# Relative-bias tables staged through a DRAM row table and expanded by DMAs on the scalar queue, with the indexer's start condition adjusted

A Trainium2 kernel in Tile, reviewed for correctness before it was run.

## The reference

~~~python
import math
import jax, jax.numpy as jnp
from jax import lax
import numpy as np
D_MODEL = 2048
BATCH = 1
SEQ = 512
DEPTH = 1
MEM_LEN = 256
A_HEADS = 6
A_HEAD_DIM = 128
A_KV_RANK = 256
IDX_HEADS = 16
IDX_DIM = 64
TOPK_MAX = 256
Q_BLOCK = 128
B_HEADS = 12
B_KV_HEADS = 2
B_HEAD_DIM = 64
WINDOW = 128
BAND_BLOCK = 128
C_HEADS = 4
C_HEAD_DIM = 128
NUM_BUCKETS = 32
MAX_DISTANCE = 128
EPS = 1e-6
A_WIDTH = A_HEADS * A_HEAD_DIM
B_WIDTH = B_HEADS * B_HEAD_DIM
B_KV_WIDTH = B_KV_HEADS * B_HEAD_DIM
C_WIDTH = C_HEADS * C_HEAD_DIM
N_BRANCH = 3
IN_SIZES = (A_WIDTH, A_KV_RANK, IDX_HEADS * IDX_DIM, IDX_DIM, IDX_HEADS, A_WIDTH,
            B_WIDTH, B_KV_WIDTH, B_KV_WIDTH, B_WIDTH,
            C_WIDTH, C_WIDTH,
            N_BRANCH * D_MODEL)
IN_COLS = sum(IN_SIZES)
kernel_name = "hybrid_dsa_swa_memory_gated"
def rmsnorm(x, g):
    xf = x.astype(jnp.float32)
    y = xf * lax.rsqrt(jnp.mean(xf * xf, axis=-1, keepdims=True) + EPS)
    return (y * g.astype(jnp.float32)).astype(x.dtype)
def layernorm(x, g, b):
    xf = x.astype(jnp.float32)
    mu = jnp.mean(xf, axis=-1, keepdims=True)
    var = jnp.mean(jnp.square(xf - mu), axis=-1, keepdims=True)
    y = (xf - mu) * lax.rsqrt(var + EPS)
    return (y * g.astype(jnp.float32) + b.astype(jnp.float32)).astype(x.dtype)
def split_cols(y, sizes):
    cuts = np.cumsum(np.array(sizes))[:-1].tolist()
    return jnp.split(y, cuts, axis=-1)
def t5_bucket(dist):
    n = jnp.maximum(dist, 0)
    max_exact = NUM_BUCKETS // 2
    nf = jnp.maximum(n, 1).astype(jnp.float32)
    large = max_exact + (jnp.log(nf / max_exact) / math.log(MAX_DISTANCE / max_exact)
                         * (NUM_BUCKETS - max_exact)).astype(jnp.int32)
    large = jnp.minimum(large, NUM_BUCKETS - 1)
    return jnp.where(n < max_exact, n, large)
def dsa_attention(q, k, v, iq, ik, iw, bias_tab, topk):
    bsz, seq, nh, dh = q.shape
    nb = seq // Q_BLOCK
    key_pos = jnp.arange(seq, dtype=jnp.int32)
    def to_blocks(t):
        return jnp.moveaxis(t.reshape((bsz, nb, Q_BLOCK) + t.shape[2:]), 1, 0)
    def block_fn(args):
        qb, iqb, iwb, t0 = args
        tpos = t0 + jnp.arange(Q_BLOCK, dtype=jnp.int32)
        rel = jax.nn.relu(jnp.einsum('bthd,bsd->bths', iqb, ik))
        score = jnp.einsum('bths,bth->bts', rel, iwb).astype(jnp.float32)
        causal = key_pos[None, :] <= tpos[:, None]
        score = jnp.where(causal[None], score, -jnp.inf)
        _, idx = lax.top_k(score, topk)
        kg = jax.vmap(lambda kk, ii: kk[ii])(k, idx)
        vg = jax.vmap(lambda vv, ii: vv[ii])(v, idx)
        logits = jnp.einsum('bthd,btkhd->bthk', qb, kg).astype(jnp.float32) * (dh ** -0.5)
        dist = tpos[None, :, None] - idx
        bias = jnp.transpose(bias_tab[t5_bucket(dist)], (0, 1, 3, 2)).astype(jnp.float32)
        logits = jnp.where((dist >= 0)[:, :, None, :], logits + bias, -jnp.inf)
        p = jax.nn.softmax(logits, axis=-1).astype(vg.dtype)
        return jnp.einsum('bthk,btkhd->bthd', p, vg)
    t0s = jnp.arange(nb, dtype=jnp.int32) * Q_BLOCK
    out = lax.map(block_fn, (to_blocks(q), to_blocks(iq), to_blocks(iw), t0s))
    return jnp.moveaxis(out, 0, 1).reshape(bsz, seq, nh * dh)
def sliding_window_attention(q, k, v, sinks, bias_tab):
    bsz, seq, hq, dh = q.shape
    hkv = k.shape[2]
    g = hq // hkv
    blk = BAND_BLOCK
    nb = seq // blk
    qb = q.reshape(bsz, nb, blk, hkv, g, dh)
    def band(t):
        tb = t.reshape(bsz, nb, blk, hkv, dh)
        prev = jnp.concatenate([jnp.zeros_like(tb[:, :1]), tb[:, :-1]], axis=1)
        return jnp.concatenate([prev, tb], axis=2)
    kband, vband = band(k), band(v)
    logits = jnp.einsum('bnqhgd,bnkhd->bnhgqk', qb, kband).astype(jnp.float32) * (dh ** -0.5)
    qi = jnp.arange(blk, dtype=jnp.int32)[:, None]
    kj = jnp.arange(2 * blk, dtype=jnp.int32)[None, :]
    dist = blk + qi - kj
    bias = jnp.transpose(bias_tab[t5_bucket(dist)], (2, 0, 1)).reshape(hkv, g, blk, 2 * blk)
    key_pos = jnp.arange(nb, dtype=jnp.int32)[:, None, None] * blk + kj[None] - blk
    valid = (dist >= 0) & (dist < WINDOW) & (key_pos >= 0)
    logits = jnp.where(valid[None, :, None, None], logits + bias.astype(jnp.float32), -jnp.inf)
    sink = jnp.broadcast_to(sinks.astype(jnp.float32).reshape(hkv, g, 1, 1), logits.shape[:-1] + (1,))
    p = jax.nn.softmax(jnp.concatenate([logits, sink], axis=-1), axis=-1)[..., :-1]
    out = jnp.einsum('bnhgqk,bnkhd->bnqhgd', p.astype(v.dtype), vband)
    return out.reshape(bsz, seq, hq * dh)
def memory_attention(q, k, v):
    bsz, seq, nh, dh = q.shape
    logits = jnp.einsum('bthd,bmhd->bhtm', q, k).astype(jnp.float32) * (dh ** -0.5)
    p = jax.nn.softmax(logits, axis=-1).astype(v.dtype)
    return jnp.einsum('bhtm,bmhd->bthd', p, v).reshape(bsz, seq, nh * dh)
def setup_inputs(seed: int = 0) -> dict:
    key = jax.random.key(seed)
    ks = jax.random.split(key, 24)
    f32 = jnp.float32
    def w(k, shape, fan_in):
        return jax.random.normal(k, shape, f32) * (fan_in ** -0.5)
    def gain(k, shape):
        return 1.0 + 0.05 * jax.random.normal(k, shape, f32)
    return {
        "x": jax.random.normal(ks[0], (BATCH, SEQ, D_MODEL), f32),
        "mem": jax.random.normal(ks[1], (BATCH, MEM_LEN, D_MODEL), f32),
        "norm_g": gain(ks[2], (DEPTH, D_MODEL)),
        "w_in": w(ks[3], (DEPTH, D_MODEL, IN_COLS), D_MODEL),
        "kv_norm_g": gain(ks[4], (DEPTH, A_KV_RANK)),
        "w_kv_up": w(ks[5], (DEPTH, A_KV_RANK, 2 * A_WIDTH), A_KV_RANK),
        "idx_k_ln_g": gain(ks[6], (DEPTH, IDX_DIM)),
        "idx_k_ln_b": 0.02 * jax.random.normal(ks[7], (DEPTH, IDX_DIM), f32),
        "q_norm_a": gain(ks[8], (DEPTH, A_HEAD_DIM)),
        "k_norm_a": gain(ks[9], (DEPTH, A_HEAD_DIM)),
        "q_norm_b": gain(ks[10], (DEPTH, B_HEAD_DIM)),
        "k_norm_b": gain(ks[11], (DEPTH, B_HEAD_DIM)),
        "sinks_b": 0.5 * jax.random.normal(ks[12], (DEPTH, B_HEADS), f32),
        "mem_norm_g": gain(ks[13], (DEPTH, D_MODEL)),
        "w_mem_kv": w(ks[14], (DEPTH, D_MODEL, 2 * C_WIDTH), D_MODEL),
        "q_norm_c": gain(ks[15], (DEPTH, C_HEAD_DIM)),
        "k_norm_c": gain(ks[16], (DEPTH, C_HEAD_DIM)),
        "w_up_a": w(ks[17], (DEPTH, A_WIDTH, D_MODEL), A_WIDTH),
        "w_up_b": w(ks[18], (DEPTH, B_WIDTH, D_MODEL), B_WIDTH),
        "w_up_c": w(ks[19], (DEPTH, C_WIDTH, D_MODEL), C_WIDTH),
        "gate_bias": 0.02 * jax.random.normal(ks[20], (DEPTH, N_BRANCH * D_MODEL), f32),
        "w_o": w(ks[21], (DEPTH, D_MODEL, D_MODEL), D_MODEL),
        "rel_bias": 0.5 * jax.random.normal(ks[22], (NUM_BUCKETS, A_HEADS + B_HEADS), f32),
    }
def reference(x, mem, norm_g, w_in, kv_norm_g, w_kv_up, idx_k_ln_g, idx_k_ln_b,
              q_norm_a, k_norm_a, q_norm_b, k_norm_b, sinks_b, mem_norm_g, w_mem_kv,
              q_norm_c, k_norm_c, w_up_a, w_up_b, w_up_c, gate_bias, w_o, rel_bias):
    bsz, seq, _ = x.shape
    mlen = mem.shape[1]
    topk = min(TOPK_MAX, seq // 4)
    bias_a = rel_bias[:, :A_HEADS]
    bias_b = rel_bias[:, A_HEADS:]
    for l in range(DEPTH):
        h = rmsnorm(x, norm_g[l])
        (a_q, a_ckv, i_q, i_k, i_w, a_gate,
         b_q, b_k, b_v, b_gate,
         c_q, c_gate, mix_gate) = split_cols(h @ w_in[l], IN_SIZES)
        ckv = rmsnorm(a_ckv, kv_norm_g[l])
        a_k, a_v = jnp.split(ckv @ w_kv_up[l], 2, axis=-1)
        qa = rmsnorm(a_q.reshape(bsz, seq, A_HEADS, A_HEAD_DIM), q_norm_a[l])
        ka = rmsnorm(a_k.reshape(bsz, seq, A_HEADS, A_HEAD_DIM), k_norm_a[l])
        va = a_v.reshape(bsz, seq, A_HEADS, A_HEAD_DIM)
        iq = i_q.reshape(bsz, seq, IDX_HEADS, IDX_DIM)
        ik = layernorm(i_k, idx_k_ln_g[l], idx_k_ln_b[l])
        iw = i_w * (IDX_HEADS ** -0.5) * (IDX_DIM ** -0.5)
        oa = dsa_attention(qa, ka, va, iq, ik, iw, bias_a, topk) * jax.nn.silu(a_gate)
        qb = rmsnorm(b_q.reshape(bsz, seq, B_HEADS, B_HEAD_DIM), q_norm_b[l])
        kb = rmsnorm(b_k.reshape(bsz, seq, B_KV_HEADS, B_HEAD_DIM), k_norm_b[l])
        vb = b_v.reshape(bsz, seq, B_KV_HEADS, B_HEAD_DIM)
        ob = sliding_window_attention(qb, kb, vb, sinks_b[l], bias_b) * jax.nn.silu(b_gate)
        m_k, m_v = jnp.split(rmsnorm(mem, mem_norm_g[l]) @ w_mem_kv[l], 2, axis=-1)
        qc = rmsnorm(c_q.reshape(bsz, seq, C_HEADS, C_HEAD_DIM), q_norm_c[l])
        kc = rmsnorm(m_k.reshape(bsz, mlen, C_HEADS, C_HEAD_DIM), k_norm_c[l])
        vc = m_v.reshape(bsz, mlen, C_HEADS, C_HEAD_DIM)
        oc = memory_attention(qc, kc, vc) * jax.nn.silu(c_gate)
        g_a, g_b, g_c = jnp.split(jax.nn.sigmoid(mix_gate + gate_bias[l]), N_BRANCH, axis=-1)
        merged = g_a * (oa @ w_up_a[l]) + g_b * (ob @ w_up_b[l]) + g_c * (oc @ w_up_c[l])
        x = x + merged @ w_o[l]
    return x
_drawn_inputs = setup_inputs
def setup_inputs(seed=0):
    import zlib
    import numpy as np
    out = dict(_drawn_inputs(seed))
    spreads = {}
    factors = {'norm_g': 4.296,
     'kv_norm_g': 8.0,
     'idx_k_ln_g': 7.504,
     'idx_k_ln_b': 8.0,
     'q_norm_a': 8.0,
     'k_norm_a': 8.0,
     'q_norm_b': 8.0,
     'k_norm_b': 8.0,
     'sinks_b': 200.0,
     'mem_norm_g': 8.0,
     'q_norm_c': 8.0,
     'k_norm_c': 8.0,
     'gate_bias': 8.0}
    for name, (base, spread) in spreads.items():
        noise = np.random.default_rng([zlib.crc32(name.encode()), seed]).standard_normal(out[name].shape)
        drawn = base * np.exp(spread * noise) if base else spread * noise
        out[name] = __import__('jax').numpy.asarray(drawn.astype(out[name].dtype))
    for name, factor in factors.items():
        out[name] = (out[name] * factor).astype(out[name].dtype)
    return out
~~~

## The kernel before

This version passed the check below.

Parts that the change does not touch are left out, as marked.

~~~python
import math
from collections import deque
from contextlib import ExitStack
import numpy as np
import concourse.bass as bass
import concourse.tile as tile
from concourse import mybir
from concourse._compat import with_exitstack
F32 = mybir.dt.float32
F32R = mybir.dt.float32r
AF = mybir.ActivationFunctionType
ALU = mybir.AluOpType
AX = mybir.AxisListType
PSUM = bass.MemoryType.PSUM
DRAM = bass.MemoryType.DRAM
D, T, ML, KT = 2048, 512, 256, 16
EPS = 1e-6
NEG = -1e30
WG = 336
CUT = -2e38
GONE = -3e38
FUT = -1e38
HA, HB, HC, HI = 6, 12, 4, 16
TOPK = 128
O_AQ, O_CKV, O_IQ, O_IK, O_IW = 0, 768, 1024, 2048, 2112
O_AG, O_BQ, O_BK, O_BV, O_BG = 2128, 2896, 3664, 3792, 3920
O_CQ, O_CG, O_MIX = 4688, 5200, 5712
P_NG, P_MG, P_KVG, P_LNG, P_LNB = 0, 16, 32, 34, 35
P_QA, P_KA, P_QB, P_KB, P_QC, P_KC = 36, 37, 38, 39, 40, 41
P_SINK, P_GB = 42, 54
NP = 102
C_ID, C_CEN, C_CM, C_ONE, C_BLK, C_64, C_NH = 0, 128, 256, 384, 385, 387, 388
NC_ = 412
B_PERM = [h for i in range(6) for h in (i, 6 + i)]
LG = {"c0": 1, "c1": 2, "c2": 3, "c3": 1, "a0": 3, "a1": 1, "a2": 3, "a3": 3, "b0": 2, "b1": 1, "b2": 2, "b3": 2, "b4": 2, "kb0": 6, "kb1": 4, "kb2": 2, "kb3": 3, "kv0": 1, "kv1": 2, "kv2": 1, "kv3": 1, "m0": 6, "m1": 4, "m2": 3, "m3": 4, "m4": 7, "m5": 3, "l0": 5, "l1": 3, "l2": 3, "l3": 4, "r0": 1, "r1": 1, "r2": 1, "iq": 1, "limit": 3, "gapc": 5, "gapa": 6, "gapb": 6, "cb0": 1, "cb1": 1, "cb2": 1, "cb3": 1, "ol": 3, "s1": 9, "s2": 5, "s3": 5, "s4": 2, "nq0a": 3, "nq1a": 1, "pta": 1, "nq0b": 3, "nq1b": 1, "ptb": 1, "nq0c": 3, "nq1c": 1, "ptc": 1}
class Pump:
# ... lines 37 to 58 left out
    def drain(self):
        while self.bg or self.act or self.wait:
            self()
PRODS = [("A11", "B11", True), ("S2", "T2", True), ("S1", "T1", True), ("A12", "B21", False),
         ("S3", "T3", False), ("S4", "B22", False), ("A22", "T4", True)]
LA = 4
def _stream():
    mix = [("mix", j, d) for d in range(0, KT, 2) for j in range(3)]
    s = [("bkv",), mix.pop(0)] + [("iq", j) for j in range(4)] + [mix.pop(0)]
    for name, n in (("c", HC), ("a", HA), ("b", 6)):
        for h in range(n):
            s += [(name, h), mix.pop(0)]
# ... lines 71 to 73 left out
STREAM = _stream()
@with_exitstack
def hybrid_layer(ctx: ExitStack, tc: tile.TileContext, xT, memT, memR, w_g1, w_un, w_up, params, consts, rel1, onehot, out):
    nc = tc.nc
    ctx.enter_context(tc.manual_schedule())
    act, dve, pool_e, pe, sync = nc.scalar, nc.vector, nc.gpsimd, nc.tensor, nc.sync
    pump = Pump()
    done = {}
    def open_pool(name, side="left", space=None):
        st = ctx.enter_context(ExitStack())
        kw = {"space": space} if space is not None else {"side": side}
        return st.enter_context(tc.tile_pool(name=name, bufs=1, **kw)), st
    cst, _ = open_pool("cst")
    ps, _ = open_pool("ps", space=PSUM)
    dr, _ = open_pool("dr", space=DRAM)
    hp, _ = open_pool("hp")
    wp, _ = open_pool("wp")
    hx, hx_s = open_pool("hx")
    uid = [0]
    def nm(s):
        uid[0] += 1
        return f"{s}_{uid[0]}"
    def psum(tag, name="p"):
        return ps.tile([128, 512], F32, tag=tag, name=nm(name), bufs=2 if tag == "qk" else 1)
    room_ = {"sm": 1, "qk": 0, "pt": 0}
    def take(tag):
        while not room_[tag]:
            yield
        room_[tag] -= 1
        return psum(tag)
    def give(tag):
        room_[tag] += 1
    pc = cst.tile([128, NP], F32, name="pc")
    cc = cst.tile([128, NC_], F32, name="cc")
    ident = cc[:, C_ID:C_ID + 128]
    ones1 = cc[:, C_ONE:C_ONE + 1]
    blk2 = cc[:, C_BLK:C_BLK + 2]
    iwt = cst.tile([128, 4, HI], F32, name="iwt")
    hb = cst.tile([128, 48], F32, name="hb")
    gk = cst.tile([128, 3], F32, name="gk")
    nsink = cst.tile([128, HB], F32, name="nsink")
    hth = hp.tile([128, KT, T], F32R, name="hth")
    htl = hp.tile([128, KT, T], F32R, name="htl")
    hxt, hxf = {}, {}
    def hx_new(k, dt):
        (hxf if dt == F32 else hxt)[k] = hx.tile([128, 6, 256], dt, tag=f"hx{k}", bufs=1, name=nm("hx"))
    ra_d = dr.tile([HA, 128, 640], F32, name="ra_d")
    rb_d = dr.tile([HB, 128, 384], F32, name="rb_d")
    kv_d = dr.tile([HA, 128, 1024], F32, name="kv_d")
    bk_d = dr.tile([128, 1024], F32, name="bk_d")
    og_d = dr.tile([KT, 128, T], F32, name="og_d")
    th_d = dr.tile([48, 128, T], F32, name="th_d")
    def prm(c, n=1):
        return pc[:, c:c + n]
    at = {}
    split_src = []
    POS = {}
    def plan(i, f):
        at.setdefault(i, []).append(f)
    tiles_ = {}
    def dma_unit(key, src, tag, pool, bufs):
        def f():
            t = pool().tile([128, 1024], F32, tag=tag, bufs=bufs, name=nm("w" + tag))
            sync.dma_start(t[:, :src.shape[-1]], src)
            tiles_[key] = t
        return f
    def raw(key, src):
        return dma_unit(key, src, "raw", lambda: wp, 3)
    def stp(tag):
        return done["stp1" if tag in ("A11", "A21", "S1", "S2") else "stp2"]
    def w_sum(i, key, a, b, op, new=True):
        def f(h):
            if h == 0:
                tiles_[key] = stp(key[-1]).tile([128, 1024], F32, tag=key[-1], bufs=1, name=nm("w" + key[-1])) if new else tiles_[b]
            s = slice(512 * h, 512 * h + 512)
            pool_e.tensor_tensor(out=tiles_[key][:, s], in0=tiles_[a][:, s], in1=tiles_[b][:, s], op=op)
        for h in range(2):
            plan(i + h, lambda h=h: f(h))
    def src(key, a, b):
        return lambda: tiles_[key][:, a:b]
    def singles(name, units):
        for n, a in enumerate(units):
            POS[name, n] = i = len(split_src)
            w = a.shape[-1] // 2
            if i:
                plan(i - 8, raw((name, n), a))
            split_src.extend([src((name, n), 0, w), src((name, n), w, 2 * w)])
    def pairs(name, units, i0):
        for n in range(len(units) // 4):
            POS[name, n] = i = len(split_src)
            key = lambda a: (name, n, a)
            def pos(x, first):
# ... lines 166 to 174 left out
            for a, _, _ in PRODS:
                split_src.extend([src(key(a), 0, 512), src(key(a), 512, 1024)])
    un = [w_un[k] for k in range(w_un.shape[0])]
    singles("g1", [w_g1[k] for k in range(8)])
    singles("mem", un[:16])
# ... lines 180 to 186 left out
    NH = len(split_src)
# ... lines 188 to 190 left out
    POOL_LO = ()
    def split(i):
        if i >= NH:
            return
        s = split_src[i]()
        w = s.shape[-1]
        h = wp.tile([128, 512], F32R, tag="wh", bufs=6, name=nm("wh"))
        l = wp.tile([128, 512], F32R, tag="wl", bufs=6, name=nm("wl"))
# ... lines 199 to 207 left out
    def next_hb():
# ... lines 209 to 211 left out
        return hb_ready.pop(i)
    def mm3(o, ah, al, bh, bl, first, last, n1=None):
        pe.matmul(o, ah, bh, start=first, stop=False, skip_group_check=True)
        pe.matmul(o, ah, bl, start=False, stop=False, skip_group_check=True)
        pe.matmul(o, al, bh, start=False, stop=last, skip_group_check=True)
    def mmf(o, a, b, first=True, last=True):
        pe.matmul(o, a, b, start=first, stop=last)
    def rsq(src, n, mul, eps, tag="rs"):
        v = cst.tile([128, 8], F32, tag="rv", name=nm("rv"), bufs=2)
        r = cst.tile([128, 8], F32, tag=tag, name=nm("r"), bufs=8)
        dve.tensor_scalar(out=v[:, :n], in0=src, scalar1=float(mul), scalar2=float(eps), op0=ALU.mult, op1=ALU.add)
        pool_e.tensor_tensor(out=r[:, :n], in0=v[:, :n], in1=cc[:, C_NH:C_NH + n], op=ALU.pow)
        return r
    def bcast(o, r, n, c0=0, w=1):
        for i in range(n):
            mmf(o[:, i * 128:i * 128 + 128], r[:, c0 + w * i:c0 + w * i + 1].to_broadcast([128, 128]), ident)
    def colsums(o, sq, sel, parts=1):
        w = sel.shape[-1]
        for i in range(4):
            mmf(o[:, i * w:(i + 1) * w], sq[:, i * 128:i * 128 + 128], sel)
# ... lines 232 to 243 left out
    def tl(tag, shape=(128, 512), dt=F32):
        return ws["pool"].tile(list(shape), dt, tag=tag, name=nm(tag), bufs=ws["bufs"][tag])
    SW = {1: (0, 256), 2: (256, 384), 3: (640, 512)}
    Wk = tk.tile([128, 4 * WG], F32, name="Wk")
    kc = cs.tile([128, HC, ML], F32, name="kc")
    vc = cs.tile([128, 2, HC * 128], F32, name="vc")
    a1 = cs.tile([128, T], F32R, name="ika1")
    a2 = cs.tile([128, T], F32R, name="ika2")
# ... lines 252 to 256 left out
    ckh = ckp.tile([128, 2, T], F32R, name="ckh")
    ckl = ckp.tile([128, 2, T], F32R, name="ckl")
# ... lines 259 to 263 left out
    def xf(k):
        if k not in hxf and k < 8:
            hx_new(k, F32)
        return hxf[k % 8][:, 2 * (k // 8):2 * (k // 8) + 2, :]
    def x_dma(c):
        for k in (2 * c, 2 * c + 1):
            sync.dma_start(xf(k), xT[k].rearrange("p (a b) -> p a b", a=2))
    def x_split(k):
        hi, lo = (t[:, k, :].rearrange("p (a b) -> p a b", a=2) for t in (hth, htl))
# ... lines 273 to 281 left out
    MR, MS = {}, {}
    def m_dma(c):
        t = mp.tile([128, 2, ML], F32, tag="mr", bufs=2, name=nm("mr"))
        sync.dma_start(t, memT[2 * c:2 * c + 2].rearrange("k p t -> p k t"))
        MR[c] = t
    def m_split(c):
        t = MR.pop(c)
        h = mp.tile([128, 2, ML], F32R, tag="mh", bufs=2, name=nm("mh"))
        l = mp.tile([128, 2, ML], F32R, tag="ml", bufs=2, name=nm("ml"))
# ... lines 291 to 312 left out
    act.activation(gk, gk, AF.Exp)
    sync.dma_start(pc, params)
    t = wp.tile([128, 1024], F32, tag="raw", bufs=3, name=nm("wraw"))
    for k in range(2):
        sync.dma_start(xf(k), xT[k].rearrange("p (a b) -> p a b", a=2))
        sync.dma_start(t[:, k * WG:k * WG + WG], w_g1[0, :, k * WG:k * WG + WG])
    tiles_["g1", 0] = t
    for i in range(-8, 0):
        step(i)
        if i == -6:
            sync.dma_start(cc, consts)
    def g_rms():
        sm = yield from take("sm")
        for i in range(4):
            mmf(sm[:, i:i + 1], accx[:, i * 128:i * 128 + 128], ones1)
        yield from lag("r0")
        done["rx"] = r = rsq(sm[:, :4], 4, 1.0 / D, EPS)
        give("sm")
        yield from lag("r1")
# ... lines 332 to 335 left out
        give("sm")
        done["rb"] = True
    g1 = [psum(t, "g1") for t in ("o", "a", "b", "c")]
    for k in range(KT):
# ... lines 340 to 346 left out
    for i in range(4):
        if i % 2 == 0:
            act.activation(zt[:, i, :], g1[i][:, :WG], AF.Copy, scale=done["rx"][:, i:i + 1])
        else:
            dve.tensor_scalar(out=zt[:, i, :], in0=g1[i][:, :WG], scalar1=done["rx"][:, i:i + 1], scalar2=None, op0=ALU.mult)
    dve.tensor_scalar(out=hb, in0=prm(P_GB, 48), scalar1=0.5, scalar2=None, op0=ALU.mult)
    dve.tensor_scalar(out=nsink, in0=prm(P_SINK, HB), scalar1=-1.0, scalar2=None, op0=ALU.mult)
    for i, (a, b) in enumerate(((P_QA, P_KA), (P_QB, P_KB), (P_QC, P_KC))):
        dve.tensor_tensor(out=gk[:, i:i + 1], in0=prm(a), in1=prm(b), op=ALU.mult)
    def ssum(o, a, n):
        dve.tensor_reduce(out=o[:, :n], in_=a, axis=AX.X, op=ALU.add)
    def small():
        return cst.tile([128, 8], F32, tag="ss", name=nm("ss"), bufs=8)
    def g_lat():
# ... lines 361 to 369 left out
        yield from lag("l1")
        dve.tensor_tensor(out=ck, in0=ck, in1=r[:, :4, None].to_broadcast([128, 4, 256]), op=ALU.mult)
        yield from lag("l2")
        b = [psum("b"), psum("c")]
# ... lines 374 to 380 left out
    def g_ik():
        ik = zt[:, :, 0:64]
        mu, ss = small(), small()
        ssum(mu, ik, 4)
        act.activation(iwt, zt[:, :, 64:64 + HI], AF.Copy, scale=1.0 / 32.0)
        yield
        dve.scalar_tensor_tensor(ik, mu[:, :4, None].to_broadcast([128, 4, 64]), -1.0 / 64, ik, op0=ALU.mult, op1=ALU.add)
        t = tl("rl", (128, 4, 128))
        yield
        act.activation(t[:, :, :64], ik, AF.Square)
        yield
        ssum(ss, t[:, :, :64], 4)
        r = rsq(ss[:, :4], 4, 1.0 / 64, EPS)
        yield
        for x in range(2):
            pool_e.tensor_tensor(out=t[:, :, 64 * x:64 * x + 64], in0=ik, in1=r[:, :4, None].to_broadcast([128, 4, 64]), op=ALU.mult)
        yield from lag(2)
        a = yield from take("sm")
# ... lines 399 to 407 left out
        dve.tensor_tensor(out=a2, in0=t, in1=a1.bitcast(F32), op=ALU.subtract)
        done["ik"] = True
    def g_comb():
        while "rb" not in done:
            yield
        nxt, f = {}, None
        def low(k, j, e):
            e.tensor_tensor(out=htl[:, k + 8 * j, :], in0=nxt[k][:, j, :], in1=hth[:, k + 8 * j, :].bitcast(F32), op=ALU.subtract)
        def high(k, j):
            act.copy(hth[:, k + 8 * j, :], nxt[k][:, j, :])
        def norm(k, j):
            if k < 8:
                if j == 0:
                    nxt[k] = cb.tile([128, 2, T], F32, tag="xr", bufs=2, name=nm("xr"))
# ... lines 422 to 427 left out
        for k in range(9):
# ... lines 429 to 434 left out
            f = cb.tile([128, 3, 256], F32, tag="tf", bufs=1, name=nm("tf"))
# ... lines 436 to 449 left out
            act.copy(hxt[k][:, 0:3, :], f)
        done["comb"] = True
    pump.back(g_lat())
    pump.back(g_comb())
# ... lines 454 to 463 left out
    def scaled(r, n):
        return r[:, :n, None].to_broadcast([128, n, 128])
    kraw = kc.rearrange("p a b -> p (a b)").rearrange("p (i a b) -> p i a b", i=2, a=HC)
    for i in range(2):
# ... lines 468 to 472 left out
    mp_s.close()
    done["stp1"], stp1_s = open_pool("stp1")
    def g_mem():
        ms, ss = small(), small()
        def load(c):
            t = tl("mr")
            sync.dma_start(t, memR[c // 4, :, (c % 4) * 512:(c % 4) * 512 + 512])
            return t
        t = [load(0), load(1)]
# ... lines 482 to 497 left out
        for i in range(2):
            s = slice(HC * i, HC * i + HC)
            dve.tensor_scalar(out=ss[:, s], in0=ss[:, s], scalar1=rm[:, i:i + 1], scalar2=None, op0=ALU.mult)
        rk = rsq(ss, 2 * HC, 1.0 / 128, EPS)
        yield from lag("m3")
        for i in range(2):
            s = slice(HC * i, HC * i + HC)
            dve.tensor_scalar(out=rk[:, s], in0=rk[:, s], scalar1=r[:, i:i + 1], scalar2=None, op0=ALU.mult)
            pool_e.tensor_tensor(out=kraw[:, i], in0=kraw[:, i], in1=scaled(rk[:, s], HC), op=ALU.mult)
            dve.tensor_scalar(out=vc[:, i, :], in0=vc[:, i, :], scalar1=r[:, i:i + 1], scalar2=None, op0=ALU.mult)
        yield from lag("m4")
        b = []
# ... lines 510 to 514 left out
        for i in range(2):
            act.activation(kc[:, :, i * 128:i * 128 + 128], b[i].rearrange("p (a b) -> p a b", a=HC), AF.Copy, scale=gk[:, 2:3])
            give("qk")
        done["kc"] = True
    def kv_group(n, i, p):
        nk = (0, 2, 4)[n]
# ... lines 521 to 526 left out
        if nk < 4:
            v = tl("sq")
            act.copy(v[:, w:], p[:, w:])
            h0 = 0 if n == 1 else 2
            sync.dma_start(kv_d[h0:h0 + 4 - nk, :, 512 + i * 128:640 + i * 128].rearrange("h p c -> p h c"),
                           v[:, w:].rearrange("p (h c) -> p h c", c=128))
        if not nk:
            return
        yield from lag("kv0")
        ss = small()
        ssum(ss, sq[:, :nk, :], nk)
        r = rsq(ss[:, :nk], nk, 1.0 / 128, EPS)
        yield from lag("kv1")
        kt = tl("t2", (128, 4, 128))
        dve.tensor_tensor(out=kt[:, :nk, :], in0=pk, in1=scaled(r, nk), op=ALU.mult)
        yield from lag("kv2")
        b = yield from take("qk")
        for h in range(nk):
            pe.transpose(b[:, h * 128:h * 128 + 128], kt[:, h, :], ident)
        yield from lag("kv3")
        o = tl("sq")
        act.activation(o[:, :w], b[:, :w], AF.Copy, scale=gk[:, 0:1])
        give("qk")
        h0 = 4 if n == 1 else 0
        sync.dma_start(kv_d[h0:h0 + nk, :, t].rearrange("h p c -> p h c"), o[:, :w].rearrange("p (h c) -> p h c", c=128))
    for n in range(3):
        if n == 2:
            while "comb" not in done:
                pump()
            cb_s.close()
            done["stp2"], stp2_s = open_pool("stp2")
        hbs = [next_hb(), next_hb()]
        for i in range(4):
            p = psum("abco"[i], "pk")
            t = slice(i * 128, i * 128 + 128)
            for k in range(2):
                mm3(p, ckh[:, k, t], ckl[:, k, t], hbs[k][0], hbs[k][1], k == 0, k == 1)
            pump.back(kv_group(n, i, p))
            pump()
    def g_rel():
        relt = cst.tile([33, 18], F32, name="relt")
        sync.dma_start(relt, rel1)
        while "ik" not in done:
            yield
        oh = [tl("rl", (33, 512)) for _ in range(2)]
        for j in range(2):
            sync.dma_start(oh[j], onehot[:, j * 512:j * 512 + 512])
        yield from lag(8)
        for j in range(2):
            b = yield from take("sm")
            mmf(b[0:18, :], relt, oh[j])
            yield
            act.copy(oh[j][0:18], b[0:18, :])
            give("sm")
        yield from lag(2)
        for dst, j, r, c0, c1 in ((ra_d[:, :, 0:512], 0, 0, 0, 512), (ra_d[:, :, 512:640], 1, 0, 0, 128), (rb_d, 1, HA, 128, 512)):
            n = dst.shape[0]
            sync.dma_start(dst, oh[j][r:r + n, None, c0:c1].to_broadcast([n, 128, c1 - c0]))
        done["rel"] = True
    def hpart(name, k):
        if name in ("B11", "T1"):
            c = 0 if name == "B11" else 256
            return hth[:, k, c:c + 256], htl[:, k, c:c + 256]
        if name in ("B21", "B22"):
            c = 0 if name == "B21" else 256
            return hth[:, 8 + k, c:c + 256], htl[:, 8 + k, c:c + 256]
        i = int(name[1]) - 2
        return hxt[k][:, i, :], hxt[k][:, 3 + i, :]
    prod = [0]
    pend = []
    def flush():
        while pend:
            pend.pop(0)()
    def evac_add(n, p, ev, x0, x1, put):
        lo, hi = slice(0, 256), slice(256, 512)
        def e(name):
            ev[name] = stp("ev").tile([128, 256], F32, tag="ev", bufs=4, name=nm(name))
            return ev[name]
        def onto(t, u, eng=pool_e):
            eng.tensor_tensor(out=t, in0=u, in1=t, op=ALU.add)
        if n == 0:
            act.copy(e("u1"), p)
        elif n == 1:
            onto(x0[:, hi], ev["u1"])
            onto(x0[:, hi], p, dve)
        elif n == 2:
            onto(x1[:, hi], p, dve)
        elif n == 3:
            onto(x0[:, lo], p, dve)
        elif n == 4:
            dve.tensor_tensor(out=e("u3"), in0=p, in1=ev["u1"], op=ALU.add)
            onto(x1[:, hi], ev["u3"])
            onto(x1[:, lo], ev["u3"])
            put(1, hi)
        elif n == 5:
            onto(x0[:, hi], p, dve)
            put(0, slice(0, 512))
        else:
            onto(x1[:, lo], p, dve)
            put(1, lo)
    def pair(z0, z1, fin, onto=None):
        ev = {}
        o = {}
        def e(name):
            ev[name] = stp("ev").tile([128, 256], F32, tag="ev", bufs=4, name=nm(name))
# ... lines 632 to 648 left out
            elif n == 5:
                add(o[0][:, 256:], p, "u2")
            else:
                add(o[1][:, :256], p, "u3")
                fin(o[0], o[1])
        bank = {}
        for n, (_, hn, first) in enumerate(PRODS):
            b = "abc"[prod[0] % 3]
            prod[0] += 1
            if first:
                bank[b] = psum(b)[:, :256]
            p = bank[b]
            for half in range(2):
                wh, wl = next_hb()
                for kk in range(4):
                    k = 4 * half + kk
                    s = slice(kk * 128, kk * 128 + 128)
                    bh, bl = hpart(hn, k)
                    mm3(p, wh[:, s], wl[:, s], bh, bl, first and k == 0, k == 7)
                flush()
                pump()
            if onto:
                pend.append(lambda n=n, p=p: evac_add(n, p, ev, *onto))
            else:
                pend.append(lambda n=n, p=p: evac(n, p))
    def stack(z, tag):
        e = tl(tag, dt=F32R)
        o = tl(tag, dt=F32R)
        act.copy(e[0:64], z[0:64])
        act.copy(o[64:128], z[64:128])
        dve.tensor_tensor(out=e[64:128], in0=z[0:64], in1=e[0:64].bitcast(F32), op=ALU.subtract)
        dve.tensor_tensor(out=o[0:64], in0=z[64:128], in1=o[64:128].bitcast(F32), op=ALU.subtract)
        return e, o
    def stat():
        return cst.tile([128, 4], F32, tag="st", name=nm("st"), bufs=18)
    iq = {}
    def g_index():
        def weigh(rl, h, ti, w):
            s = sv(Wk, ti)
            if h == 0:
                dve.tensor_scalar(out=s, in0=rl[:, :w], scalar1=iwt[:, ti, 0:1], scalar2=None, op0=ALU.mult)
            else:
                dve.scalar_tensor_tensor(s, rl[:, :w], iwt[:, ti, h:h + 1], s, op0=ALU.mult, op1=ALU.add)
        late = []
        for h in range(HI):
            while h not in iq or "rel" not in done:
                yield
            q = iq.pop(h)
            for ti in (3, 2, 1):
                w = 128 * (ti + 1)
                if len(late) == 2:
                    weigh(*late.pop(0))
                if late:
                    late[0] = late[0]()
                p = yield from take("qk")
                lt = q[:, ti * 128:ti * 128 + 128]
                pe.matmul(p[:, :w], lt, a1[:, :w], start=True, stop=False)
                pe.matmul(p[:, :w], lt, a2[:, :w], start=False, stop=True)
                def relu(p=p, h=h, ti=ti, w=w):
                    rl = tl("rl")
                    act.activation(rl[:, :w], p[:, :w], AF.Relu)
                    give("qk")
                    return rl, h, ti, w
                late.append(relu)
                yield
        weigh(*late.pop(0))
        weigh(*late.pop(0)())
        for ti in (1, 2, 3):
            d = sv(Wk, ti, ti * 128)
            dve.tensor_tensor(out=d, in0=d, in1=cc[:, C_CM:C_CM + 128], op=ALU.add)
        for ti in (1, 2, 3):
            top8(sv(Wk, ti))
            yield
        pump.long.append(g_topk())
    def top8(s):
        m8 = cst.tile([128, 8], F32, tag="m8", name=nm("m8"), bufs=2)
        dve.max(out=m8, in_=s)
        dve.match_replace(out=s, in_to_replace=m8, in_values=s, imm_value=GONE)
    def g_topk():
        for ti in (1, 2, 3):
            for r in range(1, TOPK // 8):
                top8(sv(Wk, ti))
                yield from lag(2)
            dve.tensor_scalar(out=sv(Wk, ti), in0=sv(Wk, ti), scalar1=CUT, scalar2=NEG, op0=ALU.is_gt, op1=ALU.mult)
        done["mask"] = True
    G, Q, RQ, TB, KV, OP = {}, {}, {}, {}, {}, {}
    OROW = {"a": 0, "c": 6, "b": 10}
    def room(d, n):
        while len(d) >= n:
            pump()
    def gate_fin(z, key):
# ... lines 740 to 744 left out
    def norm_q(key, z, sel, dh):
        n = 4 * sel.shape[1]
        if n > 4:
            sq = tl("sq")
# ... lines 749 to 770 left out
    def finish(key, o):
        og = tl("t2")
        dve.scalar_tensor_tensor(og, o, 0.5, G.pop(key), op0=ALU.mult, op1=ALU.mult)
        sync.dma_start(og_d[OROW[key[0]] + key[1]], og)
        for d in (Q, RQ, TB, KV, OP):
            d.pop(key, None)
    def probs_to_pt(name, blocks):
        b = yield from take("pt")
# ... lines 779 to 786 left out
    def c_unit(h, tp):
        key = ("c", h)
        while key not in RQ or key not in G:
            yield
        q, rq = Q[key], RQ[key]
        p = yield from take("qk")
        for i in range(2):
            ti = 2 * tp + i
            mmf(p[:, i * 256:i * 256 + 256], q[:, ti * 128:ti * 128 + 128], kc[:, h, :])
        yield from lag("c0")
        p3 = p.rearrange("p (a b) -> p a b", a=2)
        st, zz, rz = stat(), stat(), stat()
        dve.tensor_reduce(out=st[:, :2], in_=p3, axis=AX.X, op=ALU.max, negate=True)
        dve.tensor_tensor(out=st[:, 2:4], in0=st[:, :2], in1=rq[:, 2 * tp:2 * tp + 2], op=ALU.mult)
        l = tl("L", (128, 2, 256))
# ... lines 802 to 804 left out
        give("qk")
        yield from lag("c1")
        dve.reciprocal(rz[:, :2], zz[:, :2])
        for i in range(2):
            dve.tensor_scalar(out=l[:, i, :], in0=l[:, i, :], scalar1=rz[:, i:i + 1], scalar2=None, op0=ALU.mult)
        yield from lag("c2")
        pt = yield from probs_to_pt("c", [l[:, i, j * 128:j * 128 + 128] for j in range(2) for i in range(2)])
# ... lines 812 to 820 left out
    def a_load(h):
        room(TB, 2)
        t = tl("T")
        sync.dma_start(t, bass.AP(tensor=ra_d.tensor, offset=ra_d.offset + h * 128 * 640 + 127, ap=[[639, 128], [1, 512]]))
        kv = tl("kv", (128, 1024))
        sync.dma_start(kv, kv_d[h])
        TB["a", h], KV["a", h] = t, kv
    def a_unit(h, ti):
        key = ("a", h)
        while key not in RQ or "mask" not in done or key not in G:
            yield
        q, rq, tb, kv = Q[key], RQ[key], TB[key], KV[key]
# ... lines 833 to 840 left out
        if ti:
            dve.tensor_tensor(out=l[:, :w], in0=l[:, :w], in1=sv(Wk, ti), op=ALU.add)
        dve.tensor_reduce(out=st[:, 0:1], in_=l[:, :w], axis=AX.X, op=ALU.max, negate=True)
        act.activation(l[:, :w], l[:, :w], AF.Exp, bias=st[:, 0:1], accum_out=st[:, 1:2])
        yield from lag("a1")
        dve.reciprocal(rz[:, 0:1], st[:, 1:2])
        dve.tensor_scalar(out=l[:, :w], in0=l[:, :w], scalar1=rz[:, 0:1], scalar2=None, op0=ALU.mult)
        yield from lag("a2")
        pt = yield from probs_to_pt("a", [l[:, j * 128:j * 128 + 128] for j in range(ti + 1)])
# ... lines 850 to 858 left out
    def kv_b(zk, zv):
        def g():
# ... lines 861 to 873 left out
            give("sm")
            sync.dma_start(bk_d[:, 512:], zv)
            yield from lag("kb2")
            ss = small()
            ssum(ss, sq, 8)
            r = rsq(ss, 8, 1.0 / 64, EPS)
            yield
            dve.tensor_tensor(out=k, in0=k, in1=r[:, :, None].to_broadcast([128, 8, 64]), op=ALU.mult)
            yield from lag("kb3")
            b = yield from take("pt")
# ... lines 884 to 888 left out
            give("pt")
            sync.dma_start(bk_d[:, :512], zk)
        pump.back(g())
    def b_start():
        z = tl("t2")
        sync.dma_start(z, bk_d[:, :512])
        kb1, kb2 = tl("kb1", (128, 2, T), F32R), tl("kb2", (128, 2, T), F32R)
        vb = tl("vb")
        sync.dma_start(vb, bk_d[:, 512:])
        yield from lag(4)
        for x in range(2):
# ... lines 900 to 904 left out
            yield
        done["kb"] = kb1, kb2, vb
    def b_load(i):
        room(TB, 2)
        t = tl("T")
        for x in range(2):
            sync.dma_start(t[:, x * 256:x * 256 + 256],
                           bass.AP(tensor=rb_d.tensor, offset=rb_d.offset + (i + 6 * x) * 128 * 384 + 127, ap=[[383, 128], [1, 256]]))
        TB["b", i] = t
    def b_unit(i, ti):
        key = ("b", i)
        while key not in RQ or key not in G:
            yield
        kb1, kb2, vb = done["kb"]
        q, rq, tb = Q[key], RQ[key], TB[key].rearrange("p (a b) -> p a b", a=2)
        c0 = 128 if ti == 0 else 0
        w = 256 - c0
        s0 = max(0, ti - 1) * 128
        p = yield from take("qk")
        p = p.rearrange("p (a b) -> p a b", a=2)
        for x in range(2):
            lt = q[x][:, ti * 128:ti * 128 + 128]
            pe.matmul(p[:, x, :], lt, kb1[:, x, s0:s0 + 256], start=True, stop=False)
            pe.matmul(p[:, x, :], lt, kb2[:, x, s0:s0 + 256], start=False, stop=True)
        yield from lag("b0")
        l = tl("L", (128, 2, 256))
        st, zz, rz = stat(), stat(), stat()
        for x in range(2):
            dve.scalar_tensor_tensor(l[:, x, c0:], p[:, x, :w], rq[:, 2 * ti + x:2 * ti + x + 1], tb[:, x, c0:], op0=ALU.mult, op1=ALU.add)
        give("qk")
        dve.tensor_reduce(out=st[:, 0:2], in_=l[:, :, c0:], axis=AX.X, op=ALU.max, negate=True)
        dve.tensor_tensor(out=st[:, 0:2], in0=st[:, 0:2], in1=nsink[:, 2 * i:2 * i + 2], op=ALU.min)
        dve.tensor_tensor(out=st[:, 2:4], in0=st[:, 0:2], in1=prm(P_SINK + 2 * i, 2), op=ALU.add)
        for x in range(2):
            act.activation(l[:, x, c0:], l[:, x, c0:], AF.Exp, bias=st[:, x:x + 1], accum_out=zz[:, x:x + 1])
        act.activation(zz[:, 2:4], st[:, 2:4], AF.Exp)
        yield from lag("b1")
        dve.tensor_tensor(out=rz[:, 0:2], in0=zz[:, 0:2], in1=zz[:, 2:4], op=ALU.add)
        dve.reciprocal(rz[:, 2:4], rz[:, 0:2])
        for x in range(2):
            dve.tensor_scalar(out=l[:, x, c0:], in0=l[:, x, c0:], scalar1=rz[:, 2 + x:3 + x], scalar2=None, op0=ALU.mult)
        yield from lag("b2")
        nb = w // 128
        yield from lag("b3")
        pt = yield from probs_to_pt("b", [l[:, x, c0 + j * 128:c0 + j * 128 + 128] for x in range(2) for j in range(nb)])
        yield from lag("b4")
        if ti == 0:
# ... lines 952 to 958 left out
        if ti == 3:
            yield
            finish(key, o)
    def o_split(dst, t):
        h, l = dst
        act.copy(h, t)
        dve.tensor_tensor(out=l, in0=t, in1=h.bitcast(F32), op=ALU.subtract)
    def o_load(name, dst):
        t = deque()
        for k in range(len(dst) + 1):
            if k >= 1:
                o_split(dst[k - 1], t.popleft())
            if k < len(dst):
                t.append(tl("og"))
                sync.dma_start(t[-1], og_d[OROW[name] + k])
            yield from lag("ol")
        done["o", name] = True
    BASE = {"t2": 4, "G": 2, "sq": 1, "L": 3, "PT": 2}
    def t2():
        return tl("t2")
    last = max(i for i, x in enumerate(STREAM) if x[0] == "b") + 3
    for n, item in enumerate(STREAM):
        kind = item[0]
        if n == last:
# ... lines 983 to 989 left out
            pump.back(o_load("c", ox[:4]))
        if item[0] not in ("mix", "iq") and item[-1] in ("bkv", 0):
            flush()
        if item == ("iq", 0):
            flush()
            pump.drain()
            ck_s.close()
            switch("iq", {"t2": 4, "stk": 6, "rl": 2, "mr": 2})
            pump.back(g_mem())
            pump.back(g_index())
# ... lines 1000 to 1018 left out
        if kind == "bkv":
            pair(t2, t2, kv_b)
        elif kind == "iq":
            def fin(z0, z1, item=item):
                st = [stack(z, "stk") for z in (z0, z1)]
                def ready():
                    yield from lag("iq")
                    for x in range(2):
                        j = 2 * item[1] + x
                        iq[2 * j], iq[2 * j + 1] = st[x]
                pump.back(ready())
            pair(t2, t2, fin)
        elif kind == "mix":
            def fin(z0, z1, item=item):
                _, j, d = item
                for x, z in enumerate((z0, z1)):
                    act.activation(z, z, AF.Tanh, bias=hb[:, 16 * j + d + x:16 * j + d + x + 1], scale=0.5)
                    sync.dma_start(th_d[3 * (d + x) + j], z)
            pair(t2, t2, fin)
        else:
# ... lines 1039 to 1058 left out
    ORDER = [k + 8 * j for k in range(8) for j in range(2)]
    TH = deque()
    todo = deque((d, j) for j in (2, 0, 1) for d in ORDER)
    def th_load():
        if todo:
            d, j = todo.popleft()
            TH.append(tl("t2"))
            sync.dma_start(TH[-1], th_d[3 * d + j])
    def half(dst, lo, a, n):
        act.activation(dst, a, AF.Copy, scale=0.5)
        yield from lag(n)
        dve.scalar_tensor_tensor(lo, a, 0.5, dst.bitcast(F32), op0=ALU.mult, op1=ALU.subtract)
    def parts(d, t, m, v):
        k, j, last = d % 8, d // 8, d == KT - 1
# ... lines 1073 to 1095 left out
    for j, name, src_o, nk in ((2, "c", ox, 4), (0, "a", ha, 6), (1, "b", ox, 6)):
        if name == "c":
            pump.back(o_load("a", ha))
        elif name == "a":
            pump.back(o_load("b", ox))
        while ("o", name) not in done:
            pump()
        for d in ORDER:
# ... lines 1104 to 1131 left out
    XO = {}
    def xo(c):
        if c < KT:
            XO[c] = tl("t2")
            sync.dma_start(XO[c], xT[c])
    xo(0)
    xo(1)
    for c in range(0, KT, 2):
# ... lines 1140 to 1142 left out
        def put(i, s, c=c):
            sync.dma_start(out[c + i][:, s], XO[c + i][:, s])
        pair(None, None, None, (x0, x1, put))
        xo(c + 3)
    flush()
# ... lines 1148 to 1152 left out
def _consts():
# ... lines 1154 to 1157 left out
    p = np.arange(128)
    c[:, C_CM:C_CM + 128] = np.where(p[None, :] > p[:, None], FUT, 0.0)
    c[:, C_ONE] = 1.0
    c[:64, C_BLK] = 1.0
# ... lines 1162 to 1172 left out
def _layout(x, mem, norm_g, w_in, kv_norm_g, w_kv_up, idx_k_ln_g, idx_k_ln_b, q_norm_a, k_norm_a, q_norm_b, k_norm_b,
            sinks_b, mem_norm_g, w_mem_kv, q_norm_c, k_norm_c, w_up_a, w_up_b, w_up_c, gate_bias, w_o, rel_bias):
    W = w_in[0]
# ... lines 1176 to 1189 left out
    P = {"bkv": pairs(W[:, O_BK:O_BK + 128], W[:, O_BV:O_BV + 128]),
# ... lines 1191 to 1222 left out
def kernel(**inputs):
# ... lines 1224 to 1228 left out
    for name, a in arrays.items():
        a = np.ascontiguousarray(a)
        feed[f"in_{name}"] = a
        ins[name] = nc.dram_tensor(f"in_{name}", a.shape, mybir.dt.from_np(a.dtype), kind="ExternalInput").ap()
    o = nc.dram_tensor("out_0", (KT, 128, T), F32, kind="ExternalOutput").ap()
# ... lines 1234 to 1239 left out
~~~

## The change

The 18 bias rows that the one-hot matmul produces are first stored compactly in a new DRAM tile `rel_d` of shape [18, 1024]. The 128-fold expansion into `ra_d` and `rb_d` then reads that table from DRAM, with the 128 copies as the outermost dimension, and is issued from the scalar engine's queue. The two SBUF tiles `oh` are therefore free after two small stores instead of being held through the large broadcasts. The indexer needs only the normalised index keys, so it starts on `"ik"` and does not wait for the bias tables.

~~~diff
--- before.py
+++ after.py
@@ -116,8 +116,9 @@
     htl = hp.tile([128, KT, T], F32R, name="htl")
     hxt, hxf = {}, {}
     def hx_new(k, dt):
         (hxf if dt == F32 else hxt)[k] = hx.tile([128, 6, 256], dt, tag=f"hx{k}", bufs=1, name=nm("hx"))
+    rel_d = dr.tile([18, 1024], F32, name="rel_d")
     ra_d = dr.tile([HA, 128, 640], F32, name="ra_d")
     rb_d = dr.tile([HB, 128, 384], F32, name="rb_d")
     kv_d = dr.tile([HA, 128, 1024], F32, name="kv_d")
     bk_d = dr.tile([128, 1024], F32, name="bk_d")
@@ -578,12 +579,13 @@
             yield
             act.copy(oh[j][0:18], b[0:18, :])
             give("sm")
         yield from lag(2)
-        for dst, j, r, c0, c1 in ((ra_d[:, :, 0:512], 0, 0, 0, 512), (ra_d[:, :, 512:640], 1, 0, 0, 128), (rb_d, 1, HA, 128, 512)):
-            n = dst.shape[0]
-            sync.dma_start(dst, oh[j][r:r + n, None, c0:c1].to_broadcast([n, 128, c1 - c0]))
-        done["rel"] = True
+        for j in range(2):
+            sync.dma_start(rel_d[:, j * 512:j * 512 + 512], oh[j][0:18])
+        yield from lag(8)
+        act.dma_start(ra_d.rearrange("h p c -> p h c"), rel_d[None, 0:HA, 0:640].to_broadcast([128, HA, 640]))
+        act.dma_start(rb_d.rearrange("h p c -> p h c"), rel_d[None, HA:, 640:].to_broadcast([128, HB, 384]))
     def hpart(name, k):
         if name in ("B11", "T1"):
             c = 0 if name == "B11" else 256
             return hth[:, k, c:c + 256], htl[:, k, c:c + 256]
@@ -690,9 +692,9 @@
             else:
                 dve.scalar_tensor_tensor(s, rl[:, :w], iwt[:, ti, h:h + 1], s, op0=ALU.mult, op1=ALU.add)
         late = []
         for h in range(HI):
-            while h not in iq or "rel" not in done:
+            while h not in iq or "ik" not in done:
                 yield
             q = iq.pop(h)
             for ti in (3, 2, 1):
                 w = 128 * (ti + 1)
~~~

## The check

The check is the build for the chip, then a run in the instruction-level simulator with its race detector on. The run must end, and the outputs must be finite and agree with the reference within bounds. The ways it can end:

A. it passes
B. a data race: two accesses to the same memory (SBUF, PSUM or DRAM) that nothing orders, a PSUM bank conflict among them
C. a semaphore race: a wait that different increments can meet, or an increment or clear that is not ordered with a wait and can change what the wait sees
D. deadlock or hang: instructions wait on each other for ever, whether the build finds the cycle, the simulator stops, or the run times out
E. NaN or inf turns up in an output or on the way
F. wrong values: finite, but they differ from the reference by more than the check allows
G. a read of memory that was never written or still holds another tile's data, or an access out of bounds
H. the build refuses the kernel: no space, an operand or instruction that the hardware rules do not allow, or a check of the builder such as low-precision accumulation
I. the chip stops the program with an error

## The review, before the run

**The `rl` slots (least trusted).** `g_rel` holds two tiles, `oh = [tl("rl", (33, 512)) for _ in range(2)]`. The pool opened by `switch("iq", {... "rl": 2 ...})` has exactly two `rl` slots. `relu()` in `g_index` also takes `tl("rl")`.

The old guard `"rel" not in done` put every access to `oh` ahead of the first index tile. The new guard `"ik"` does not. If a relu is emitted while `oh` is live, it sits on the scalar queue ahead of `act.copy(oh[j][0:18], ...)` and waits for a slot that this later copy must help release. That would be a deadlock.

The listing omits the line that queues `g_rel`, so the order has to be counted:
- **Queued at `("iq", 0)` after `pump.drain()`, with `g_ik` already drained.** `oh` is allocated at pump 1, and `lag(8)` leads to the matmul at about pump 9. The copies fall at about 10 and 11, and after `lag(2)` the stores to `rel_d` fall at about 13. They are the last use of `oh`.
- **The index side.** `pair` pumps 14 times, its last evacuation is flushed in the next pair, and `ready()` lags one more. `iq[0]` therefore exists at about pump 16, and the first relu runs one trip later, at about 17. The margin is about four pumps.
- **Queued before `("iq", 0)`.** `pump.drain()` finishes `g_rel` before `g_index` exists.
- **`g_ik` and `g_rel` both queued at `("iq", 0)`.** `oh` would live from about pump 10 to 22, and the relu at 17 would deadlock. The `"ik"` wait inside `g_rel` keeps this case open. `g_ik` depends only on `zt`, which is ready long before, so the case looks less likely.

The new `lag(8)` comes after the last use of `oh`, so it does not lengthen the hold.

**`rel_d` write to read.** Two sync-queue DMAs write it and two scalar-queue DMAs read it. The Trainium skill's DMA page says that issue order, even on one queue, does not order a dependent DMA; a completion wait is needed. `rel_d` is a tracked DRAM tile and both reads are traced after both writes, so the framework emits that wait. `lag(8)` is only there to avoid a stall. If the scalar queue does wait, it waits on stores whose data comes only from earlier copies, so the data gives no cycle.

**`ra_d` and `rb_d` write to read.** `a_load` and `b_load` read through hand-built access patterns on the same tensor handles, as before. The writer moves to another queue but is still a tracked access. A rearranged `h p c -> p h c` destination is already used for `kv_d`. The first `("a", h)` item comes many pairs later, after all `iq` and `c` items, so the writes are traced first.

**Coverage and indices.** `rel_d` columns 0:512 come from `oh[0]` and 512:1024 from `oh[1]`, rows 0:18, so all of it is written. Columns 0:640 equal the old 512 from `oh[0]` plus 0:128 from `oh[1]`. Columns 640:1024 equal the old `oh[1]` 128:512, which is 384 wide. Rows 0:6 and 6:18 match `HA` and `HB`. The last word `a_load` reads within a head is 127 + 639·127 + 511 = 81791, below 81920.

**DMA legality.** The transfers are DRAM to DRAM, fp32 to fp32, with three dimensions. The zero step is on the source only. There are 768 and 1536 runs, and an outer size of 128 spreads over 16 engines, far below the descriptor limit. HWDGE from the scalar queue is allowed.

**`Wk`, `a1`, `a2`.** The index needs `g_ik` finished, and `"ik"` still guarantees that.

**Removed flag.** No other visible line reads `done["rel"]`. A hidden reader would loop for ever at build.

**PSUM.** The use of bank `sm` through `take` and `give` is unchanged.

**Numerics.** The same fp32 bytes are copied.

Chances: A 0.68, B 0.05, C 0.02, D 0.15, E 0.01, F 0.03, G 0.03, H 0.03, I 0.00.

Forecast: A

## The result

The version deadlocked.

~~~text
DeadlockException: Deadlock detected!
Tile mr_500_2373 (needed by I-2374, InstDMACopy from kernel.py::480) is waiting for a slot of tag 'mr' of pool 'iq' (bufs=2); all of that tag's slots are held by mr_449_2111, mr_471_2236.
Tile rl_494_2347 (needed by I-2348, InstActivation from kernel.py::711) is waiting for a slot of tag 'rl' of pool 'iq' (bufs=2); all of that tag's slots are held by rl_459_2174, rl_460_2175.
Tile wS2_531_2513 (needed by I-2514, InstTensorTensor from kernel.py::150) is waiting for a slot of tag 'S2' of pool 'stp1' (bufs=1); all of that tag's slots are held by wS2_463_2182.
Tile p_502_2378 (needed by I-2379, InstMatmult from kernel.py::707) is waiting for a slot of tag 'qk' of pool 'ps' (bufs=2); all of that tag's slots are held by p_488_2323, p_495_2349.
If the tiles on a line above must be live at the same time, raise bufs= for their tag or give some of them another tag.
  line 1236, in kernel: with tile.TileContext(nc) as tc:
~~~

## The repair

A later version passed the same check. Against the failing version:

~~~diff
--- before.py
+++ after.py
@@ -576,18 +576,19 @@
         for j in range(2):
             b = yield from take("sm")
             mmf(b[0:18, :], relt, oh[j])
             yield
             act.copy(oh[j][0:18], b[0:18, :])
             give("sm")
         yield from lag(2)
         for j in range(2):
             sync.dma_start(rel_d[:, j * 512:j * 512 + 512], oh[j][0:18])
+        done["rel"] = True
         yield from lag(8)
         act.dma_start(ra_d.rearrange("h p c -> p h c"), rel_d[None, 0:HA, 0:640].to_broadcast([128, HA, 640]))
         act.dma_start(rb_d.rearrange("h p c -> p h c"), rel_d[None, HA:, 640:].to_broadcast([128, HB, 384]))
     def hpart(name, k):
         if name in ("B11", "T1"):
             c = 0 if name == "B11" else 256
             return hth[:, k, c:c + 256], htl[:, k, c:c + 256]
         if name in ("B21", "B22"):
             c = 0 if name == "B21" else 256
@@ -687,19 +688,19 @@
     def g_index():
         def weigh(rl, h, ti, w):
             s = sv(Wk, ti)
             if h == 0:
                 dve.tensor_scalar(out=s, in0=rl[:, :w], scalar1=iwt[:, ti, 0:1], scalar2=None, op0=ALU.mult)
             else:
                 dve.scalar_tensor_tensor(s, rl[:, :w], iwt[:, ti, h:h + 1], s, op0=ALU.mult, op1=ALU.add)
         late = []
         for h in range(HI):
-            while h not in iq or "ik" not in done:
+            while h not in iq or "rel" not in done:
                 yield
             q = iq.pop(h)
             for ti in (3, 2, 1):
                 w = 128 * (ti + 1)
                 if len(late) == 2:
                     weigh(*late.pop(0))
                 if late:
                     late[0] = late[0]()
                 p = yield from take("qk")
~~~

## Which parts matter

Each of these was run through the same check:

- only the part of the repair at lines 585 to 585 (from `yield from lag(8)`) of the failing version: deadlocked, as before

## Why

**The fault.** The change replaces the guard of `g_index`, `"rel" not in done`, by `"ik" not in done`, and deletes `done["rel"] = True`. The old guard looked like a wait for the bias tables. It also kept `g_index` from tracing any tile until `g_rel` had traced every use of its two `oh` tiles. Both generators take tiles of tag `rl`, which has two slots in pool `iq` (`"rl": 2`).

**Who holds the slots.** The holders are `rl_459_2174` and `rl_460_2175`. Their names are consecutive, as `oh = [tl("rl", (33, 512)) for _ in range(2)]` gives. Two relu tiles cannot be consecutive, because `take("qk")` names a PSUM tile between them. The waiter `rl_494_2347` is written by I-2348, the activation of `relu()`. The next number, `p_495_2349`, is the `take("qk")` that follows `late[0] = late[0]()`.

**Code order.**
1. `oh` is taken at 2174 and 2175 and is first written by the one-hot loads.
2. The relu I-2348 on the scalar queue comes next and needs a third `rl` slot.
3. At least one use of `oh` comes later in code. On the queues that use `oh`, the listed waiters are I-2348 on the scalar queue, I-2374 on the sync queue and I-2379 on the tensor queue. With engines issuing in code order, any use of `oh` numbered below 2348 would already have been issued.

**The cycle.** The relu waits for an `oh` slot. `act.copy(oh[j][0:18], b[0:18, :])`, if still to come, stands behind the relu on the same queue. The matmul `mmf(b[0:18, :], relt, oh[j])`, if it comes after I-2379, stands behind it on the tensor queue. I-2379 waits for a `qk` bank which the relu has to read first. The stores to `rel_d`, in any case, need the copies.

**A rough count.** `p_495_2349` and `p_502_2378` are 29 numbers apart, taken here as one resume of `g_index`. From 2175 to 2348 there are 173, about six resumes. If `lag(8)` lasts eight resumes, `g_rel` had not yet traced the `oh` matmuls when the relu was traced. `lag` and `Pump` are left out of the listing, so this is an estimate.

**The repair.** It sets `done["rel"] = True` after the two stores to `rel_d`, the last uses of `oh`, and restores the wait on `"rel"`. No index tile can then precede a use of `oh` in code order. This cures the cycle and does not merely silence the check. It still lets the index start before the two large broadcasts. The wait on `"ik"` is not lost, since `g_rel` itself waits for `"ik"` before taking `oh`.

The run of parts shows that the flag alone changes nothing: it deadlocked as before, because no visible line reads it. The guard alone was not run. By the visible code it would wait for a flag that nothing sets. The staging through `rel_d` and the move to the scalar queue stay in the passing version, so they do not cause the deadlock by themselves.

**Not settled.** The readers of `mr_449_2111` and `mr_471_2236`, and the release of `wS2_463_2182`, lie in lines left out. Those two waits are probably consequences. Which use of `oh` closed the cycle first, and where `g_rel` and `g_ik` are queued, are not shown.

## On a chip

The build stops here, so no program reaches a chip. If these waits were emitted anyway, the program would hang: the Trainium skill's tensor engine page says ScalarE's queue is strict FIFO, so the relu would block the scalar copy that its slot depends on, if, as the rough count suggests, that copy comes later. That rests on this page and the code; nothing was run on a chip.

## The review in hindsight

The review found the mechanism and described it correctly: a relu traced while `oh` is live waits for a slot that a later `act.copy` must help release. It forecast A all the same, with D at 0.15.

The step that went wrong is "`g_ik` depends only on `zt`, which is ready long before, so the case looks less likely." That judged when `g_ik` runs by when its data is ready, although its place in the queue was not visible. The review's own figures for that case, `oh` from about pump 10 and the relu at 17, fit the tool's numbers (about six resumes). The four-pump margin of the first case also rested on that unseen schedule.

The visible code pointed the other way. Once the `"rel"` guard was gone, no visible line ordered the relu tiles after the last use of `oh`. `g_ik` also takes `tl("rl", (128, 4, 128))`, and the only visible slot list with `rl` is the one in `switch("iq", ...)`. That suggests, without proving, that `g_ik` ran in that phase.

The points on `rel_d`, coverage, indices and DMA legality stand: the same staging is in the version that passed.

## What to carry to other kernels

When a wait between two interleaved generators is weakened, list everything it ordered, including tiles that share a tag, and not only the data it is named after. Count the tag's slots against all generators that can be live together. If only a count of pump trips separates a holder's last use from the next taker, do not rule out a deadlock; look for the line of code that enforces the order. A flag set at the right place does nothing until the taker waits on it: with the flag alone this kernel still deadlocked.
